# A change to a kernel

A Trainium2 kernel in Tile. Each change is traced through the code before it is run; then its result is given, and at the end why.

## The inputs

From the reference program:

~~~python
D_MODEL = 2048
BATCH = 1
SEQ = 256
DEPTH = 1
HEAD_DIM = 128
A_Q_HEADS = 8
A_KV_HEADS = 2
A_GROUP = A_Q_HEADS // A_KV_HEADS
A_HALF_WINDOW = 128
A_BLOCK = 128
B_PATTERNS = ((128, 1), (512, 4), (2048, 16))
B_N_GROUPS = len(B_PATTERNS)
B_HEADS_PER_GROUP = 4
B_HEADS = B_N_GROUPS * B_HEADS_PER_GROUP
B_BLOCK = 64
N_BUCKETS = 32
MAX_DISTANCE = 1024
N_BIAS_HEADS = A_Q_HEADS + B_HEADS
A_Q_W = A_Q_HEADS * HEAD_DIM
A_KV_W = A_KV_HEADS * HEAD_DIM
B_W = B_HEADS * HEAD_DIM
B_OUT_W = B_HEADS_PER_GROUP * HEAD_DIM
IN_PROJ_W = A_Q_W + 2 * A_KV_W + 3 * B_W + 2 * D_MODEL
D_FF = 11 * D_MODEL // 4
CONV_WIDTH = 3
PLE_DIM = 256
RMS_EPS = 1e-6
NEG_INF = -1e30
kernel_name = "hybrid_gated_window_dilated_encoder"
_drawn_inputs = setup_inputs
def setup_inputs(seed: int = 0) -> dict:
    key = jax.random.key(seed)
    ks = jax.random.split(key, 20)
    f32 = jnp.float32
    def nrm(k, shape, scale):
        return jax.random.normal(k, shape, f32) * scale
    def gain(k, shape):
        return 1.0 + 0.05 * jax.random.normal(k, shape, f32)
    return {
        "x": nrm(ks[0], (BATCH, SEQ, D_MODEL), 1.0),
        "p": nrm(ks[1], (DEPTH, BATCH, SEQ, PLE_DIM), 1.0),
        "rel_bias_table": nrm(ks[2], (N_BUCKETS, N_BIAS_HEADS), 0.5),
        "attn_norm": gain(ks[3], (DEPTH, D_MODEL)),
        "w_in": nrm(ks[4], (DEPTH, D_MODEL, IN_PROJ_W), D_MODEL ** -0.5),
        "sink_a": nrm(ks[5], (DEPTH, A_Q_HEADS), 0.5),
        "w_branch_a": nrm(ks[6], (DEPTH, A_Q_W, D_MODEL), A_Q_W ** -0.5),
        "w_branch_b": nrm(ks[7], (DEPTH, B_OUT_W, D_MODEL), B_OUT_W ** -0.5),
        "w_out": nrm(ks[8], (DEPTH, D_MODEL, D_MODEL), D_MODEL ** -0.5),
        "ffn_norm": gain(ks[9], (DEPTH, D_MODEL)),
        "w_ffn_gate": nrm(ks[10], (DEPTH, D_MODEL, D_FF), D_MODEL ** -0.5),
        "w_ffn_up": nrm(ks[11], (DEPTH, D_MODEL, D_FF), D_MODEL ** -0.5),
        "conv_w": nrm(ks[12], (DEPTH, CONV_WIDTH, D_FF), CONV_WIDTH ** -0.5),
        "conv_b": nrm(ks[13], (DEPTH, D_FF), 0.02),
        "w_ffn_down": nrm(ks[14], (DEPTH, D_FF, D_MODEL), D_FF ** -0.5),
        "ple_norm": gain(ks[15], (DEPTH, D_MODEL)),
        "w_ple_gate": nrm(ks[16], (DEPTH, D_MODEL, D_MODEL), D_MODEL ** -0.5),
        "w_ple_proj": nrm(ks[17], (DEPTH, PLE_DIM, D_MODEL), PLE_DIM ** -0.5),
        "final_norm": gain(ks[18], (D_MODEL,)),
    }
def setup_inputs(seed=0):
    import zlib
    import numpy as np
    out = dict(_drawn_inputs(seed))
    spreads = {}
    factors = {'attn_norm': 6.223, 'sink_a': 8.0, 'conv_b': 25.226, 'ple_norm': 54.928, 'ffn_norm': 6.725}
    for name, (base, spread) in spreads.items():
        noise = np.random.default_rng([zlib.crc32(name.encode()), seed]).standard_normal(out[name].shape)
        drawn = base * np.exp(spread * noise) if base else spread * noise
        out[name] = __import__('jax').numpy.asarray(drawn.astype(out[name].dtype))
    for name, factor in factors.items():
        out[name] = (out[name] * factor).astype(out[name].dtype)
    return out
~~~

## The kernel

This version passes the check below. Parts that the changes do not touch are left out, as marked.

~~~python
import math
from contextlib import ExitStack
import numpy as np
import concourse.bass as bass
import concourse.tile as tile
from concourse import mybir
from concourse._compat import with_exitstack
F32 = mybir.dt.float32
FR = mybir.dt.float32r
AF = mybir.ActivationFunctionType
ALU = mybir.AluOpType
AX = mybir.AxisListType
P = 128
T = 256
D = 2048
KC = D // P
HD = 128
QH, KVH = 8, 2
GRP = QH // KVH
HALF_A = 128
PATTERNS = ((128, 1), (512, 4), (2048, 16))
NG, HG = 3, 4
BH = NG * HG
NH = QH + BH
NBUCK = 32
# ... lines 26 to 32 stand in the diff
PIECE = 16
SUB = 8
AW = 3 * P
BW = T + 1
HALVES = [slice(t * P, (t + 1) * P) for t in range(2)]
TWINS = [slice(t, T, 2) for t in range(2)]
GELU_C = math.sqrt(2.0 / math.pi)
QA, KA, VA = 0, 8, 10
QB, KB, VB = 12, 24, 36
GA, GB = 48, 64
def _bucket(rel):
    half = NBUCK // 2
    exact = half // 2
    n = np.abs(rel)
    side = np.where(rel > 0, half, 0)
    nf = np.maximum(n, 1).astype(np.float64)
    large = exact + (np.log(nf / exact) / math.log(MAXD / exact) * (half - exact)).astype(np.int64)
    return side + np.where(n < exact, n, np.minimum(large, half - 1))
def _plan():
    def project(kind, i, n):
        jobs.append((kind, i, n))
    jobs = []
    for g in range(KVH):
        project("k", g, KA + g)
    for h in range(FIRST - KVH):
        project("q", h, QA + h)
    jobs.append(("v", (0, 1), (VA, VA + 1)))
    for h in range(FIRST - KVH, QH):
        project("q", h, QA + h)
    for j in range(HG):
        if j % 2 == 0:
            jobs.append(("v", (KVH + j, KVH + j + 1), (VB + j, VB + j + 1)))
        for g in range(NG):
            project("k", KVH + g * HG + j, KB + g * HG + j)
        far = [g * HG + j for g in range(1, NG)]
        jobs.append(("v", tuple(KVH + i for i in far), tuple(VB + i for i in far)))
        for g in range(NG):
            project("q", QH + g * HG + j, QB + g * HG + j)
    return jobs
# ... lines 72 to 92 stand in the diff
        stages[stage] = range(len(pieces), len(pieces) + len(items) // PIECE)
        for i in range(0, len(items), PIECE):
            pieces.append(("f", items[i:i + PIECE]))
    def quads(stage, n0, n1, pattern, k0=0):
        stages[stage] = range(len(pieces), len(pieces) + len(pattern))
        for i, c in enumerate(pattern):
            a, b = k0 + 2 * i, k0 + 2 * i + 1
            pieces.append((c, [(n0, a), (n1, a), (n1, b), (n0, b)]))
    def wide(stage, n, chunks):
        stages[stage] = range(len(pieces), len(pieces) + chunks // 4)
        for k in range(0, chunks, 4):
            pieces.append(("w", [(n, k + i) for i in range(4)]))
    a = [("w_in", k, j[2]) for k in range(KC) for j in _JOBS[:FIRST]]
    for _, _, n in _JOBS[FIRST:]:
# ... lines 107 to 127 stand in the diff
        pieces.append(("s", [(n0, 0), (n1, 0), (n1, 1), (n0, 1)]))
    quads("G0", ("w_ple_gate", 0), ("w_ple_gate", WIDE), ALT)
    for s in (2, 3):
        wide("G%d" % s, ("w_ple_gate", s * WIDE), KC)
    return pieces, stages
_PIECES, _STAGES = _pieces()
_NPIECES = len(_PIECES)
def _unit_list():
    units, of = [], []
    for p, (kind, _) in enumerate(_PIECES):
        if p == 0:
            cuts = [("n", a * P, b * P) for a, b in ((0, 3), (3, 7), (7, 11), (11, PIECE))]
# ... lines 140 to 146 stand in the diff
_UNITS, _UNITS_OF = _unit_list()
_FBLOCKS = [(u, o) for p, (kind, _) in enumerate(_PIECES) if kind == "f" for u in _UNITS_OF[p]
            for o in range((_UNITS[u][3] - _UNITS[u][2]) // P)]
# ... lines 150 to 155 stand in the diff
    const = ctx.enter_context(tc.tile_pool(name="const", bufs=1))
    wpool = ctx.enter_context(tc.tile_pool(name="wpool", bufs=1))
    big = ctx.enter_context(tc.tile_pool(name="big", bufs=1))
    dram = ctx.enter_context(tc.tile_pool(name="dram", bufs=1, space=bass.MemoryType.DRAM))
    ps = ctx.enter_context(tc.tile_pool(name="ps", bufs=1, space=bass.MemoryType.PSUM))
    sc = ctx.enter_context(tc.tile_pool(name="sc", bufs=2))
    BANK = {"M2": 0, "M3": 1, "M4": 2, "M1": 3, "M7": 4, "M5": 5, "M6": 6, "P22": 7}
    RING = {"acc": (0, 1, 2), "sp": (3, 4), "pt": (5, 6), "misc": (7,), "e": (0, 1, 2, 3, 5, 6, 4)}
    turns = {"acc": 1}
    def bank(which, *shape):
        if which in RING:
            n = turns.get(which, 0)
            turns[which] = n + 1
            which = RING[which][n % len(RING[which])]
        else:
            which = BANK[which]
        return ps.tile(list(shape) or [P, 2 * T], F32, name="bank", tag="b%d" % which, bufs=1)
    x = big.tile([P, KC, T], F32, name="x", tag="R1")
    cl = const.tile([P, 4 * KC + 4 * FC + QH], F32, name="cl")
    nc.scalar.dma_start(x[:, 0:1, :], xt[:, 0:1, :])
    nc.scalar.dma_start(cl[:, :KC], cols[:, :KC])
    ident = const.tile([P, P], F32, name="ident")
    ones = const.tile([P, P], F32, name="ones")
    nc.vector.memset(ones, 1.0)
# ... lines 180 to 182 left out
    nc.scalar.activation(warm, mhalf, AF.Tanh)
    idle = bank("misc", P, P)
    for _ in range(WARM):
        nc.tensor.matmul(idle, ones, ones, start=True, stop=True)
    def gain(i, n):
        return cl[:, i * KC + n:i * KC + n + 1]
    def tap(i, f):
        return cl[:, 4 * KC + i * FC + f:4 * KC + i * FC + f + 1]
    sinks = cl[:, 4 * KC + 4 * FC:]
    raws, made = {}, {}
    state = {"raw": 0, "unit": 0, "at": 0, "early": True,
             "u": RINGS["u"], "v": RINGS["v"]}
    def load(r, a=0, b=PIECE):
        if a == 0:
            raws[r] = wpool.tile([P, PIECE * P], F32, name="raw", bufs=3)
        nc.sync.dma_start(raws[r][:, a * P:b * P], wts[r][:, a * P:b * P])
        state["raw"] = r + 1
    def produce():
        u = state["unit"]
        p, kind, a, b = _UNITS[u]
# ... lines 203 to 209 stand in the diff
            nc.vector.tensor_tensor(q[2], q[2], q[0], op=ALU.subtract)
            nc.vector.tensor_tensor(q[3], q[3], q[2], op=ALU.subtract)
        src = raw[:, a:b]
        pool = wpool if ring == "u" else held["tok"]
# ... lines 214 to 227 stand in the diff
        while state["unit"] <= u:
            produce()
# ... lines 230 to 236 stand in the diff
        hi, lo = weights(u)
        w = slice(o * P, (o + 1) * P)
        nc.tensor.matmul(acc, hi[:, w], m, start=first, stop=False, skip_group_check=True)
        nc.tensor.matmul(acc[:, T:], lo[:, w], m[:, :T], start=False, stop=last, skip_group_check=True)
        state["at"] += 1
        if o == _LAST_OF[u]:
            drop(u)
    def product(i, moving, n, ring):
        acc = bank(ring)
        for k in range(n):
            run_due(i, k)
            block(acc, moving(k), k == 0, k == n - 1)
        return acc
    def value_product(i, paired):
        accs = [bank("acc") for _ in range(2)]
        for k in range(KC):
            run_due(i, k)
            u, o = _FBLOCKS[state["at"]]
            hi, lo = (w[:, o * P:(o + 2) * P] for w in weights(u))
            for t, acc in enumerate(accs):
                tokens = (TWINS if paired else HALVES)[t]
                xh, xl = (hs[:, k, c:c + T][:, tokens] for c in (0, T))
                nc.tensor.matmul(acc[:, :T], xh, hi, start=(k == 0), stop=False)
                nc.tensor.matmul(acc[:, :T], xh, lo, start=False, stop=False)
                nc.tensor.matmul(acc[:, :T], xl, hi, start=False, stop=(k == KC - 1))
            state["at"] += 2
            if o + 1 == _LAST_OF[u]:
                drop(u)
        return accs
    def thirds(acc, stationary, w, first, last):
        (sh, sl), (wh, wl) = stationary, w
        nc.tensor.matmul(acc, sh, wh, start=first, stop=False)
        nc.tensor.matmul(acc, sh, wl, start=False, stop=False)
        nc.tensor.matmul(acc, sl, wh, start=False, stop=last)
    def part(m, t):
        return [m[:, c + t * P:c + (t + 1) * P] for c in (0, T)]
    def quad_stage(stage, moving, combos=None, tags=("M2", "M3", "M4", "P22")):
        pieces = list(_STAGES[stage])
        accs, left = {}, {}
        held["accs"] = accs
        def acc(name):
            if name not in accs:
                accs[name] = bank(name)
                return accs[name], True
# ... lines 281 to 287 stand in the diff
            left[name] -= 1
            thirds(a, stationary, w, first, left[name] == 0)
        def cut(u, i):
            return [w[:, i * WIDE:(i + 1) * WIDE] for w in weights(u)]
        for i, p in enumerate(pieces):
# ... lines 293 to 299 stand in the diff
                    w = cut(us[c], n if c == 0 else 1 - n)
                    put(tags[2 * t + n], part((a, b)[c], t), w)
                drop(us[0])
                drop(us[1])
# ... lines 304 to 312 stand in the diff
                    if gone is not None:
                        drop(us[gone])
        return accs
    def wide_stage(stage, moving, names, joint=1):
        pieces = list(_STAGES[stage])
        accs = [bank(name) for name in names]
        alone = len(pieces) - joint
        for i, span in [(i, 1) for i in range(alone)] + [(alone, joint)]:
            g = 0
            for t in range(2):
                for c in range(4 * span):
                    run_due(stage, i, g)
                    g += 1
                    u = _UNITS_OF[pieces[i + c // 4]][c % 4 // 2]
                    w = [h[:, c % 2 * WIDE:(c % 2 + 1) * WIDE] for h in weights(u)]
                    k = 4 * i + c
                    thirds(accs[t], part(moving(k), t), w, k == 0, k == 4 * len(pieces) - 1)
                    if t and c % 2:
                        drop(u)
# ... lines 332 to 341 stand in the diff
            nc.vector.scalar_tensor_tensor(u, acc[:, :T], scale, t, op0=ALU.mult, op1=ALU.add)
        return u
    def halves(dst, src):
        nc.scalar.activation(dst[:, :T], src, AF.Copy)
        nc.vector.tensor_tensor(dst[:, T:], src, dst[:, :T].bitcast(F32), op=ALU.subtract)
    def gained(dst, src, g):
        nc.scalar.activation(dst[:, :T], src, AF.Copy, scale=g)
        nc.vector.scalar_tensor_tensor(dst[:, T:], src, g, dst[:, :T].bitcast(F32),
                                       op0=ALU.mult, op1=ALU.subtract)
# ... lines 351 to 357 stand in the diff
        nc.vector.tensor_scalar(v, s, 1.0 / D, EPS, op0=ALU.mult, op1=ALU.add)
        r = sc.tile([P, n], F32, name="rr", bufs=4)
# ... lines 360 to 373 stand in the diff
            rc[key] = root(sums(total, columns), len(columns))
            dg = diagonal(rc[key])
            at(i[1], spread, key, dg)
        at(i[0], ask)
    due, rt, rc, held = {}, {}, {}, {}
    def at(i, f, *a):
        due.setdefault(i, []).append((f, a))
    def run_due(*i):
        for f, a in due.pop(i, []):
            f(*a)
        if i[0] == "B0" and i[1] < 4:
            for k in range(2):
                run_due(NA + i[1], 2 * i[2] + k)
    att = ExitStack()
    ap_ = att.enter_context(tc.tile_pool(name="att", bufs=2))
    ya = big.tile([P, QH, 2 * T], FR, name="ya")
    yb = big.tile([P, HG, 2 * T], FR, name="yb")
    hs = big.tile([P, KC, 2 * T], FR, name="hs", tag="R0")
    tot = ap_.tile([P, T], F32, name="tot", bufs=1)
    oh = ap_.tile([NBUCK, 2 * T], F32, name="oh", tag="near", bufs=1)
    tb = sc.tile([NBUCK, NH], F32, name="tb", bufs=1)
    mk = ap_.tile([NH, 2 * T], F32, name="mk", tag="s1", bufs=2)
# ... lines 396 to 420 left out
    ready = done = 0
    for step in order:
        if len(step) == 3:
            produce()
        else:
            for k in range(*step):
                gained(hs[:, k, :], x[:, k, :], gain(0, k))
            ready = step[1]
# ... lines 429 to 442 left out
    rows = ap_.tile([NH, 2 * T], F32, name="rows", tag="s1", bufs=2)
    keep(nc.vector.tensor_tensor(rows, b, mk, op=ALU.add))
# ... lines 445 to 449 left out
    def bias(h0, n):
# ... lines 451 to 454 left out
        nc.sync.dma_start(dst, bass.AP(tensor=hold.tensor, offset=hold.offset + h0 * 2 * T,
                                       ap=lines + [[2 * T, n], [1, dst.shape[-1]]]))
    def view(a, offset, *dims):
        return bass.AP(tensor=a.tensor, offset=a.offset + offset, ap=[a.ap[0], *([step, n] for step, n in dims)])
    def paired(a, back=False):
        return view(a, T - 1, (-1, P), (-P, 2)) if back else view(a, 0, (1, P), (P, 2))
    def pairs(a):
        return view(a, 0, (2, P), (1, 2))
    qs, ks, vs = {}, {}, {}
    def thrice(out, stationary, moving, first=True, last=True):
# ... lines 465 to 522 left out
    def values(w, heads, y):
# ... lines 524 to 527 left out
        for g, (_, k) in enumerate(heads[1:]):
# ... lines 529 to 531 left out
        row = ya[:, y] if y < QH else yb[:, y - QH]
        hi, lo = row[:, :T], row[:, T:]
        if len(heads) == 1:
            ov = o[:, ::-1]
        else:
            ov, hi, lo = paired(o, True), pairs(hi), pairs(lo)
        nc.scalar.activation(hi, ov, AF.Copy)
        nc.vector.tensor_tensor(lo, ov, hi.bitcast(F32), op=ALU.subtract)
# ... lines 540 to 547 left out
    def after(job, i, acc, u=None):
        kind, n = job[0], job[1]
# ... lines 550 to 598 left out
    for i, job in enumerate(_JOBS):
        kind, n = job[:2]
        if i < FIRST:
            firsts[i] = gather(firsts[i], SCALE if kind == "q" else 1.0,
                               ap_.tile([P, T], F32, name="first", tag="k", bufs=7), keep)
            continue
        if i == FIRST:
            rms([(START, 6), (START, 12)], tot, 0, HALVES + TWINS)
            for c, (h0, h) in enumerate([(0, 4), (4, 4), (8, 4), (12, 4), (16, 4)]):
                at(((FIRST, 8), (START + 1, 8), (START + 3, 8), (START + 5, 8), (START + 7, 8))[c], bias, h0, h)
        if kind == "v":
            acc = value_product(i, n[0] >= KVH + HG)
        else:
            acc = product(i, lambda k: hs[:, k, :], KC, "acc")
        if i == FIRST:
            for e in range(FIRST):
                late = max(e - KVH, 0)
                at((START + late, 5 if late else 13), after, _JOBS[e], START, None, firsts[e])
            at((START, 13), after, job, START, acc)
        else:
            after(job, i, acc)
    held["out"] = "M1"
    cut = [slice(n * WIDE, (n + 1) * WIDE) for n in range(4)]
    def open_tok():
        att.close()
        held["tok"] = ctx.enter_context(tc.tile_pool(name="tok", bufs=1))
# ... lines 625 to 641 stand in the diff
            finish(t, n, held["accs"][names[2 * t + n]])
        at((stage, last, 0), first)
# ... lines 644 to 657 stand in the diff
        nc.vector.tensor_tensor(f[:, 1], f[:, 0], x11, op=ALU.subtract)
        nc.vector.tensor_tensor(f[:, 3], x12, f[:, 1], op=ALU.subtract)
        s = tok.tile([P, 2, 4, P], FR, name="S", tag="S%d" % tag)
        nc.scalar.activation(s[:, 0], f, AF.Copy)
        nc.vector.tensor_tensor(s[:, 1], f, s[:, 0].bitcast(F32), op=ALU.subtract)
# ... lines 663 to 669 stand in the diff
    def turn_back(which, pair, dst, src, scale):
        p = bank(which, P, 2, T)
        for k in range(2):
            for t in range(2):
                nc.tensor.transpose(p[:, k, t * P:(t + 1) * P], src(t)[:, k * P:(k + 1) * P], ident)
        if scale is None:
            d = dst[:, 2 * pair:2 * pair + 2]
            nc.scalar.activation(d[:, :, :T], p, AF.Copy, scale=0.5)
            nc.vector.scalar_tensor_tensor(d[:, :, T:], p, 0.5, d[:, :, :T].bitcast(F32),
                                           op0=ALU.mult, op1=ALU.subtract)
        else:
            for k in range(2):
                gained(dst[:, 2 * pair + k, :], p[:, k], gain(scale, 2 * pair + k))
    def merged_pair(which, pair, c):
        turn_back(which, pair, held["merged"], lambda t: c[t][:, pair % 2 * T:(pair % 2 + 1) * T], None)
    def merged_turns(stage, j, c):
        for i, when in enumerate(((stage, 0, 3), (stage, 1, 1))):
            at(when, merged_pair, "P22", 2 * j + i, c)
    def halved(r):
# ... lines 689 to 711 stand in the diff
        for half, (stage, y, names) in enumerate((("ba%d" % j, ya, ("M1", "M6")), ("bb%d" % j, yb, ("M7", "M5")))):
            accs = wide_stage(stage, lambda k: y[:, k, :], names)
            for t in range(2):
                m = c[t][:, cut[half]]
                nc.vector.scalar_tensor_tensor(m, m, 1.0, accs[t], op0=ALU.add, op1=ALU.mult)
                if half:
                    nc.vector.tensor_tensor(c[t][:, cut[0]], c[t][:, cut[0]], m, op=ALU.add)
        merged_turns("B%d" % (j + 1) if j < 3 else "D0", j, c)
    xr = big.tile([P, 2, D], F32, name="xr", tag="ya")
    def load_rows(n):
        nc.sync.dma_start(xr[:, :, cut[n]], xrow[:, :, cut[n]])
    def residual(stage, s, moving, key, square):
        wide = slice(2 * s * WIDE, 2 * (s + 1) * WIDE)
        def ready():
            for t in range(2):
                nc.vector.tensor_tensor(xr[:, t, wide], xr[:, t, wide], held["c"][t], op=ALU.add)
        def finish(t, n, a):
            r = xr[:, t, cut[2 * s + n]]
            nc.vector.tensor_tensor(r, r, a, op=ALU.add)
# ... lines 731 to 737 stand in the diff
        q = sc.tile([P, 2], F32, name="rs")
        nc.vector.tensor_tensor(q, held["ssq"][:, 0], held["ssq"][:, 1], op=ALU.add)
        return root(q, 2)
    for n in range(4):
        at(("D0", n + 1, 0), load_rows, n)
    at(("D0", 2, 4), combine, "merged", held["merged"], 6, 2)
    held["ssq"] = sc.tile([P, 2, 2], F32, name="ssq")
    residual("D0", 0, lambda k: held["merged"][:, k, :], "merged", True)
# ... lines 746 to 820 stand in the diff
    gains = last[:, 2 * D:]
    nc.sync.dma_start(gains, gainrow)
    for pair, which in enumerate(("M2", "M3", "M4", "P22")):
        at(("pp0", 0, 4 + pair), rows_pair, which, 4 + pair, pl, 2)
# ... lines 825 to 840 stand in the diff
        for e in range(4):
            at(("pp%d" % s, 0, 2 * e + 2), lambda e: project(e // 2, e % 2, held["accs"][names[e]]), e)
        quad_stage("pp%d" % s, Rows, tags=names)
        run_due("pp%d" % s, 0, 8)
    ssq = sc.tile([P, 2, 4], F32, name="ssq3", bufs=1)
    def ple(t, n, a, c):
        r = xr[:, t, cut[n]]
        nc.scalar.activation(c, a, AF.Tanh, scale=held["rp"][:, t:t + 1])
        nc.vector.scalar_tensor_tensor(c, c, 1.0, ph[:, t, cut[n]], op0=ALU.add, op1=ALU.mult)
        nc.vector.tensor_tensor(r, r, c, op=ALU.add)
        nc.scalar.activation(c, r, AF.Square, accum_out=ssq[:, t, n:n + 1])
        nc.vector.tensor_tensor(r, r, gains[:, cut[n]], op=ALU.mult)
    def first_rows(t, n, a):
        c = held["c"][t][:, cut[n]]
        nc.vector.tensor_tensor(c, a, c, op=ALU.add)
        ple(t, n, c, c)
    quads("G0", lambda k: pl[:, k, :], lambda i: combos["pl", i], first_rows)
    c = outputs()
    for a, t in zip(wide_stage("G2", lambda k: pl[:, k, :], ("M1", "M7")), range(2)):
        ple(t, 2, a, c[t][:, cut[0]])
    accs = wide_stage("G3", lambda k: pl[:, k, :], ("M5", "M6"), 2)
    known = sc.tile([P, 2], F32, name="known", bufs=1)
    nc.vector.tensor_reduce(known, ssq[:, :, :3], axis=AX.X, op=ALU.add)
    nc.vector.tensor_scalar(known, known, D * EPS, None, op0=ALU.add)
    for t in range(2):
        ple(t, 3, accs[t], c[t][:, cut[1]])
        v = sc.tile([P, 1], F32, name="v3")
        nc.vector.tensor_scalar(v, ssq[:, t, 3:], known[:, t:t + 1], 1.0 / D, op0=ALU.add, op1=ALU.mult)
        r = sc.tile([P, 1], F32, name="r3")
        nc.gpsimd.tensor_tensor(r, v, mhalf[:, :1], op=ALU.pow)
        for n in range(4):
            row = xr[:, t, cut[n]]
# ... lines 873 to 878 left out
def _layout(inputs):
# ... lines 880 to 882 left out
    wts = np.empty((_NPIECES, P, PIECE * P), f)
    for i, (kind, items) in enumerate(_PIECES):
# ... lines 885 to 888 left out
        wts[i] = np.concatenate(cols, axis=1)
# ... lines 890 to 892 left out
    pt = np.asarray(inputs["p"])[0, 0].T.reshape(2, P, T).transpose(1, 0, 2)
# ... lines 894 to 911 left out
def kernel(**inputs):
# ... lines 913 to 916 left out
    for name, a in _layout(inputs).items():
        a = np.ascontiguousarray(a)
        arrays[f"in_{name}"] = a
        args.append(nc.dram_tensor(f"in_{name}", a.shape, mybir.dt.from_np(a.dtype), kind="ExternalInput").ap())
    args.append(nc.dram_tensor("out_0", (P, 2, D), F32, kind="ExternalOutput").ap())
# ... lines 922 to 926 left out
~~~

## The check

Each version is built for the chip and then run in the instruction-level simulator with its race detector on. The run must end, and the outputs must be finite and agree with the reference within bounds. A version can fail by a data race, a semaphore race, a deadlock, NaN or inf, wrong values, a read of memory that it has not written, or a refusal by the build. The simulator fills memory that was never written with NaN and refuses most reads of bytes that still belong to an earlier tile. Tile gives a tile its slot at its first write; tiles of one tag take their slots in the order in which the code first writes them, while other ready work may be reordered; a deadlock over slots is found when the kernel is built.

## Change 1, to the kernel above

~~~diff
--- before.py
+++ after.py
@@ -26,7 +26,6 @@
 MAXD = 1024
 FF = 11 * D // 4
 FC = FF // P
-FHALF = FC // 2
 EPS = 1e-6
 NEG = -1e30
 SCALE = HD ** -0.5
@@ -72,21 +71,15 @@
 FIRST = 7
 START = FIRST + 1
 WARM = 9
-JOINT = 4
 WIDE = 2 * T
 _JOBS = _plan()
 NA = len(_JOBS)
 ALT = "SsSsSsSs"
-DOWN = "SsSsSsSsSss"
-STANDARD = "s" * 8
-def _ffn(half):
-    jobs = []
-    for f in range(FHALF + 1):
-        if f < FHALF:
-            jobs.append(("g", half * FHALF + f))
-        if f:
-            jobs.append(("u", half * FHALF + f - 1))
-    return jobs
+FIRST_GATES = "ssssSsSs"
+OUTPUT = "SdSdSdSd"
+MLP = "SSdsdSds"
+DOWN = ("SSsSsSsSssss", "SSsSsSsSss")
+MLP_GROUPS = (range(0, 6), range(6, 11))
 def _pieces():
     pieces, stages = [], {}
     def blocks(stage, items):
@@ -107,21 +100,17 @@
         a += [("w_in", k, c) for k in range(KC) for c in (n if isinstance(n, tuple) else (n,))]
     blocks("A", a)
     for j in range(4):
-        quads("B%d" % j, ("w_in", GA * P + j * WIDE), ("w_in", GB * P + j * WIDE), ALT if j else STANDARD)
+        quads("B%d" % j, ("w_in", GA * P + j * WIDE), ("w_in", GB * P + j * WIDE), ALT if j else FIRST_GATES)
         wide("ba%d" % j, ("w_branch_a", j * WIDE), QH)
         wide("bb%d" % j, ("w_branch_b", j * WIDE), HG)
     for s in range(2):
-        quads("D%d" % s, ("w_out", 2 * s * WIDE), ("w_out", (2 * s + 1) * WIDE), ALT)
-    for half in range(2):
-        names = {"g": "w_ffn_gate", "u": "w_ffn_up"}
-        jobs = [(names[kind], f) for kind, f in _ffn(half)]
-        joint = 0 if half else JOINT
-        e = [(name, k, f) for k in range(KC) for name, f in jobs[:joint]]
-        e += [(name, k, f) for name, f in jobs[joint:] for k in range(KC)]
-        blocks("E%d" % half, e)
+        quads("D%d" % s, ("w_out", 2 * s * WIDE), ("w_out", (2 * s + 1) * WIDE), OUTPUT)
+    for half, groups in enumerate(MLP_GROUPS):
+        for g in groups:
+            quads("E%d" % g, ("w_ffn_gate", g * WIDE), ("w_ffn_up", g * WIDE), MLP)
         for s in range(2):
             quads("F%d%d" % (half, s), ("w_ffn_down", 2 * s * WIDE), ("w_ffn_down", (2 * s + 1) * WIDE),
-                  DOWN, half * FHALF)
+                  DOWN[half], 4 * groups[0])
     for s in range(2):
         stages["pp%d" % s] = [len(pieces)]
         n0, n1 = ("w_ple_proj", 2 * s * WIDE), ("w_ple_proj", (2 * s + 1) * WIDE)
@@ -140,7 +129,7 @@
         elif kind == "S":
             cuts = [("n", 0, WIDE), ("n", 2 * WIDE, 4 * WIDE), ("T13", 0, 2 * WIDE), ("T24", 2 * WIDE, 4 * WIDE)]
         else:
-            cuts = [("n", 0, 2 * WIDE), ("n", 2 * WIDE, 4 * WIDE)]
+            cuts = [("n", 0, 2 * WIDE), ("d" if kind == "d" else "n", 2 * WIDE, 4 * WIDE)]
         of.append(list(range(len(units), len(units) + len(cuts))))
         units += [(p, *cut) for cut in cuts]
     return units, of
@@ -150,6 +139,7 @@
 _LAST_OF = {u: o for u, o in _FBLOCKS}
 _EARLY = [0] + list(np.cumsum([_LAST_OF[u] + 1 for u in range(40)]))
 RINGS = {"u": 6, "v": 2}
+HELD_TAGS = ({"act": (1, 2, 0, 3, 4), "next": (1, 2, 0)}, {"act": (3, 4, 0, 1, 2), "next": (3, 4, 0, 1)})
 @with_exitstack
 def _encoder(ctx: ExitStack, tc, xt, pt, xrow, cols, gainrow, table, onehot, mask, ident_in, wts, out):
     nc = tc.nc
@@ -203,7 +193,7 @@
         while state["raw"] < min(p + 3, _NPIECES):
             load(state["raw"])
         raw = raws[p]
-        ring = "u" if kind == "n" else "v"
+        ring = "u" if kind in "nd" else "v"
         if kind == "T13":
             q = [raw[:, i * WIDE:(i + 1) * WIDE] for i in range(4)]
             nc.vector.tensor_tensor(raw[:, :2 * WIDE], raw[:, WIDE:3 * WIDE], raw[:, :2 * WIDE], op=ALU.subtract)
@@ -214,14 +204,19 @@
         hi = pool.tile([P, b - a], FR, name=ring + "h", bufs=RINGS[ring])
         lo = pool.tile([P, b - a], FR, name=ring + "l", bufs=RINGS[ring])
         nc.scalar.activation(hi, src, AF.Copy)
-        nc.vector.tensor_tensor(lo, src, hi.bitcast(F32), op=ALU.subtract)
+        if kind == "d":
+            nc.scalar.activation(lo, src, AF.Copy, scale=-1.0)
+            nc.gpsimd.dma_start(lo, wts[p][:, a:b], accum_op=ALU.add)
+        else:
+            nc.vector.tensor_tensor(lo, src, hi.bitcast(F32), op=ALU.subtract)
         made[u] = (hi, lo)
         state["unit"] = u + 1
         state[ring] -= 1
     def pump():
         while not state["early"] and state["unit"] < len(_UNITS):
             p, kind = _UNITS[state["unit"]][:2]
-            if state["u" if kind == "n" else "v"] <= 0 or kind != "n" and "tok" not in held:
+            ring = "u" if kind in "nd" else "v"
+            if state[ring] <= 0 or ring == "v" and "tok" not in held:
                 break
             produce()
     def weights(u):
@@ -230,7 +225,7 @@
         return made[u]
     def drop(u):
         del made[u]
-        state["u" if _UNITS[u][1] == "n" else "v"] += 1
+        state["u" if _UNITS[u][1] in "nd" else "v"] += 1
         pump()
     def block(acc, m, first, last):
         u, o = _FBLOCKS[state["at"]]
@@ -281,7 +276,7 @@
             return accs[name], False
         for p in pieces:
             kind = _PIECES[p][0]
-            for name in (list(tags) * 2 if kind == "s" else ["M1", "M7", "M5", "M6", "M2", "M3", "M4"]):
+            for name in (list(tags) * 2 if kind in "sd" else ["M1", "M7", "M5", "M6", "M2", "M3", "M4"]):
                 left[name] = left.get(name, 0) + 1
         def put(name, stationary, w):
             a, first = acc(name)
@@ -293,7 +288,7 @@
             kind = _PIECES[p][0]
             us = _UNITS_OF[p]
             a, b = moving(2 * i), moving(2 * i + 1)
-            if kind == "s":
+            if kind in "sd":
                 for g in range(8):
                     run_due(stage, i, g)
                     t, n, c = g // 4, g // 2 % 2, g % 2
@@ -304,9 +299,10 @@
             else:
                 s = combos(i)
                 sums = [(s[:, 0, e], s[:, 1, e]) for e in range(4)]
+                plain = [("M2", part(b, 0), 1, 1, None), ("M3", sums[3], 1, 0, 1)]
+                mixed = [("M7", sums[2], 2, 1, None), ("M5", sums[0], 2, 0, 2), ("M6", sums[1], 3, 0, None)]
                 for g, (name, stationary, u, c, gone) in enumerate((
-                        ("M1", part(a, 0), 0, 0, 0), ("M7", sums[2], 2, 1, None), ("M5", sums[0], 2, 0, 2),
-                        ("M6", sums[1], 3, 0, None), ("M2", part(b, 0), 1, 1, None), ("M3", sums[3], 1, 0, 1),
+                        ("M1", part(a, 0), 0, 0, 0), *(plain + mixed if i else mixed + plain),
                         ("M4", part(b, 1), 3, 1, 3))):
                     run_due(stage, i, g)
                     put(name, stationary, cut(us[u], c))
@@ -332,10 +328,10 @@
         return accs
     keep = tc.keep_in_program_order
     def gather(acc, scale=1.0, u=None, keep=lambda ins: ins):
-        t = sc.tile([P, T], F32, name="t")
+        t = ap_.tile([P, T], F32, name="t")
         keep(nc.scalar.activation(t, acc[:, T:], AF.Copy, scale=scale))
         if u is None:
-            u = sc.tile([P, T], F32, name="u")
+            u = ap_.tile([P, T], F32, name="u")
         if scale == 1.0:
             nc.vector.tensor_tensor(u, acc[:, :T], t, op=ALU.add)
         else:
@@ -351,7 +347,7 @@
     def sums(total, columns):
         s = bank("misc", P, len(columns))
         for c, tokens in enumerate(columns):
-            nc.tensor.matmul(s[:, c:c + 1], total[:, tokens], ones[:, :1], start=True, stop=True)
+            keep(nc.tensor.matmul(s[:, c:c + 1], total[:, tokens], ones[:, :1], start=True, stop=True))
         return s
     def root(s, n):
         v = sc.tile([P, n], F32, name="rv")
@@ -360,14 +356,14 @@
         nc.gpsimd.tensor_tensor(r, v, mhalf[:, :n], op=ALU.pow)
         return r
     def diagonal(r):
-        dg = sc.tile([P, T], F32, name="rdg", bufs=1)
+        dg = ap_.tile([P, T], F32, name="rdg", bufs=1)
         for t in range(2):
             nc.vector.tensor_scalar(dg[:, t * P:(t + 1) * P], ident, r[:, t:t + 1], None, op0=ALU.mult)
         return dg
     def spread(key, dg):
         b = bank("misc", P, T)
         nc.tensor.matmul(b, ones, dg, start=True, stop=True)
-        rt[key] = sc.tile([P, T], F32, name="rms", bufs=1)
+        rt[key] = ap_.tile([P, T], F32, name="rms", bufs=1)
         nc.scalar.activation(rt[key], b, AF.Copy)
     def rms(i, total, key, columns=HALVES):
         def ask():
@@ -625,17 +621,16 @@
     def outputs():
         held["c"] = [held["tok"].tile([P, 2 * WIDE], F32, name="c", tag="c%d" % (t + 1)) for t in range(2)]
         return held["c"]
-    def row_sums(stage, last, finish, strassen=True, ready=None):
+    def row_sums(stage, last, finish, ready=None):
         names = ("M2", "M3", "M4", "P22")
         def first():
             c = outputs()
-            if strassen:
-                a = held["accs"]
-                nc.scalar.activation(c[0][:, cut[0]], a["M1"], AF.Copy)
-                nc.vector.tensor_tensor(c[0][:, cut[1]], a["M6"], c[0][:, cut[0]], op=ALU.add)
-                nc.vector.tensor_tensor(c[1][:, cut[0]], a["M7"], c[0][:, cut[1]], op=ALU.add)
-                nc.vector.tensor_tensor(c[0][:, cut[1]], a["M5"], c[0][:, cut[1]], op=ALU.add)
-                nc.vector.tensor_tensor(c[1][:, cut[1]], a["M5"], c[1][:, cut[0]], op=ALU.add)
+            a = held["accs"]
+            nc.scalar.activation(c[0][:, cut[0]], a["M1"], AF.Copy)
+            nc.vector.tensor_tensor(c[0][:, cut[1]], a["M6"], c[0][:, cut[0]], op=ALU.add)
+            nc.vector.tensor_tensor(c[1][:, cut[0]], a["M7"], c[0][:, cut[1]], op=ALU.add)
+            nc.vector.tensor_tensor(c[0][:, cut[1]], a["M5"], c[0][:, cut[1]], op=ALU.add)
+            nc.vector.tensor_tensor(c[1][:, cut[1]], a["M5"], c[1][:, cut[0]], op=ALU.add)
             if ready:
                 ready()
         def end(t, n):
@@ -644,14 +639,14 @@
         for t in range(2):
             for n in range(2):
                 at((stage, last, 2 * (2 * t + n + 1)), end, t, n)
-    def quads(stage, moving, combos, finish, strassen=True, ready=None):
+    def quads(stage, moving, combos, finish, ready=None):
         last = len(_STAGES[stage]) - 1
-        row_sums(stage, last, finish, strassen, ready)
+        row_sums(stage, last, finish, ready)
         quad_stage(stage, moving, combos)
         run_due(stage, last, 8)
     def sums_of(u, tag):
         tok = held["tok"]
-        f = tok.tile([P, 4, P], F32, name="cmb")
+        f = tok.tile([P, 4, P], F32, name="cmb", tag="cc")
         x11, x21, x12, x22 = (u[:, k, t * P:(t + 1) * P] for k in range(2) for t in range(2))
         nc.vector.tensor_tensor(f[:, 0], x21, x22, op=ALU.add)
         nc.vector.tensor_tensor(f[:, 2], x11, x21, op=ALU.subtract)
@@ -663,7 +658,7 @@
         return s
     combos = {}
     def combine(key, m, pair, tag):
-        u = held["tok"].tile([P, 2, T], F32, name="pair", bufs=2)
+        u = held["tok"].tile([P, 2, T], F32, name="ut")
         both = m[:, 2 * pair:2 * pair + 2].bitcast(F32)
         nc.vector.tensor_tensor(u, both[:, :, :T], both[:, :, T:], op=ALU.add)
         combos[key, pair] = sums_of(u, tag)
@@ -689,23 +684,22 @@
         h = sc.tile([P, 2], F32, name="rh")
         nc.vector.tensor_scalar(h, r[:, :2], 0.5, None, op0=ALU.mult)
         return h
-    at(("B0", 4, 0), open_tok)
-    for i in range(0, 8, 2):
-        at(("B0", 4 + i // 2, 4), combine, "hs", hs, i, i // 2)
+    at(("B0", 3, 0), open_tok)
+    for i, when in ((4, (3, 1)), (6, (3, 6)), (0, (5, 2)), (2, (7, 2))):
+        at(("B0", *when), combine, "hs", hs, i, i // 2)
     rh = halved(rc[0])
     for j in range(4):
         def gated(t, n, a):
             c = held["c"][t][:, cut[n]]
-            if j:
-                nc.vector.tensor_tensor(c, a, c, op=ALU.add)
-                a = c
+            nc.vector.tensor_tensor(c, a, c, op=ALU.add)
+            a = c
             nc.scalar.activation(c, a, AF.Tanh, scale=rh[:, t:t + 1])
         if j == 1:
             at(("ba1", 0, 0), combine, "merged", held["merged"], 0, 4)
         if j == 3:
             at(("B3", 2, 4), combine, "merged", held["merged"], 2, 0)
             at(("B3", 4, 4), combine, "merged", held["merged"], 4, 1)
-        quads("B%d" % j, lambda k: hs[:, k, :], lambda i: combos["hs", i], gated, j > 0)
+        quads("B%d" % j, lambda k: hs[:, k, :], lambda i: combos["hs", i], gated)
         if j == 0:
             held["merged"] = big.tile([P, KC, 2 * T], FR, name="merged", tag="R1")
         c = held["c"]
@@ -731,7 +725,7 @@
             if n and square:
                 nc.scalar.activation(held["c"][t], xr[:, t, wide], AF.Square,
                                      accum_out=held["ssq"][:, s, t:t + 1])
-        quads(stage, moving, lambda i: combos[key, i], finish, True, ready)
+        quads(stage, moving, lambda i: combos[key, i], finish, ready)
     def rows_pair(which, pair, dst, scale):
         turn_back(which, pair, dst, lambda t: xr[:, t, pair * T:(pair + 1) * T], scale)
     def rows_root():
@@ -746,75 +740,111 @@
     hf = big.tile([P, KC, 2 * T], FR, name="hf", tag="R0")
     for pair, when in enumerate((("D1", 0, 2), ("D1", 0, 5), ("D1", 1, 0), ("D1", 1, 3))):
         at(when, rows_pair, "P22", pair, hf, 1)
+    at(("D1", 1, 2), combine, "hf", hf, 0, 3)
+    at(("D1", 2, 4), combine, "hf", hf, 1, 4)
     residual("D1", 1, lambda k: held["merged"][:, k, :], "merged", True)
-    for pair, which in enumerate(("M2", "M3", "M4", "P22")):
-        at(("E0", 2 + pair), rows_pair, which, 4 + pair, hf, 1)
-    def norm_columns():
-        at(("E0", 11), spread, 1, diagonal(rows_root()))
-    at(("E0", 8), norm_columns)
+    def rows_scale():
+        held["r1"] = rows_root()
+        held["r1"] = (held["r1"], halved(held["r1"]))
+    def rows_combine(stage, pairs, tags, when):
+        for pair, tag, i in zip(pairs, tags, when):
+            at((stage, *i), combine, "hf", hf, pair, tag)
+    mlp_pairs = [i for i, c in enumerate(MLP) if c == "S"]
+    for pair, when in enumerate((("E0", 0, 2), ("E0", 0, 5), ("E0", 1, 0), ("E0", 1, 3))):
+        at(when, rows_pair, "P22", 4 + pair, hf, 1)
+    at(("E0", 4, 0), rows_scale)
+    at(("E0", 2, 4), combine, "hf", hf, 5, 0)
     def activation_row(k):
-        k %= FHALF
-        tile, k = (held["act"][0], k) if k < 16 else (held["act"][1], k - 16) if k < 20 else (held["act"][2], k - 20)
-        return tile[:, k, :]
-    def mlp(kind, n, acc):
-        tok = held["tok"]
-        if kind == "g":
-            if n % 2 == 0:
-                held["gw"] = tok.tile([P, 4, T], F32, name="gw", tag="c%d" % (n // 2 % 2 + 1))
-            c, w = (held["gw"][:, 2 * (n % 2) + i] for i in range(2))
-            u = gather(acc)
-            nc.vector.tensor_tensor(u, u, rt[1], op=ALU.mult)
-            nc.vector.tensor_scalar(c, u, tap(1, n), tap(3, n), op0=ALU.mult, op1=ALU.add)
-            nc.vector.scalar_tensor_tensor(c[:, 1:], u[:, :-1], tap(0, n), c[:, 1:], op0=ALU.mult, op1=ALU.add)
-            nc.vector.scalar_tensor_tensor(c[:, :-1], u[:, 1:], tap(2, n), c[:, :-1], op0=ALU.mult, op1=ALU.add)
-            nc.scalar.activation(w, c, AF.Square)
-            nc.vector.tensor_scalar(w, w, 0.044715, 1.0, op0=ALU.mult, op1=ALU.add)
-            nc.vector.tensor_tensor(w, w, c, op=ALU.mult)
-            nc.scalar.activation(w, w, AF.Tanh, scale=GELU_C)
-            nc.vector.scalar_tensor_tensor(c, w, 1.0, c, op0=ALU.add, op1=ALU.mult)
-            held["gelu", n] = c
-        else:
-            if n % 2 == 0:
-                held["pair"] = tok.tile([P, 2, T], F32, name="pair", bufs=2)
-            u = gather(acc, u=held["pair"][:, n % 2])
-            nc.vector.scalar_tensor_tensor(u, u, 0.5, rt[1], op0=ALU.mult, op1=ALU.mult)
-            nc.vector.tensor_tensor(u, u, held.pop(("gelu", n)), op=ALU.mult)
-            halves(activation_row(n), u)
-            pair = n % FHALF // 2
-            if n % 2 and DOWN[pair] == "S":
-                combos["act", pair] = sums_of(held["pair"], pair // 2)
-    for half in range(2):
+        i = k // 16 if k < 20 else 2
+        return held["act"][i][:, k - (0, 16, 20)[i], :]
+    def turned(n, pair, c):
+        p = bank("P22", P, 2, T)
+        for k in range(2):
+            for t in range(2):
+                at_ = n * WIDE + pair * T + k * P
+                nc.tensor.transpose(p[:, k, t * P:(t + 1) * P], c[t][:, at_:at_ + P], ident)
+        u = held["tok"].tile([P, 2, T], F32, name="ut" if n else "gt", bufs=1 if n else 2)
+        nc.scalar.activation(u, p, AF.Copy)
+        return u
+    def mixer(f, g):
+        c = held["tok"].tile([P, 2, T], F32, name="cc")
+        for k in range(2):
+            nc.scalar.activation(c[:, k], g[:, k], AF.Identity, scale=tap(1, f + k), bias=tap(3, f + k))
+            nc.vector.scalar_tensor_tensor(c[:, k, 1:], g[:, k, :-1], tap(0, f + k), c[:, k, 1:],
+                                           op0=ALU.mult, op1=ALU.add)
+            nc.vector.scalar_tensor_tensor(c[:, k, :-1], g[:, k, 1:], tap(2, f + k), c[:, k, :-1],
+                                           op0=ALU.mult, op1=ALU.add)
+        nc.scalar.activation(g, c, AF.Square, scale=math.sqrt(0.044715))
+        nc.vector.scalar_tensor_tensor(g, g, 1.0, c, op0=ALU.add, op1=ALU.mult)
+        nc.scalar.activation(g, g, AF.Tanh, scale=GELU_C)
+        nc.vector.scalar_tensor_tensor(c, g, 1.0, c, op0=ALU.add, op1=ALU.mult)
+        return c
+    def mixed(half, k, c, u):
+        nc.vector.tensor_tensor(u, u, c, op=ALU.mult)
+        for i in range(2):
+            row = activation_row(k + i)
+            if i == 0:
+                both = bass.AP(tensor=row.tensor, offset=row.offset, ap=[row.ap[0], [2 * T, 2], [1, 2 * T]])
+                nc.scalar.activation(both[:, :, :T], u, AF.Copy)
+                nc.vector.tensor_tensor(both[:, :, T:], u, both[:, :, :T].bitcast(F32), op=ALU.subtract)
+        if k // 2 in held["early"]:
+            combos["act", k // 2] = sums_of(u, held["early"][k // 2])
+    def group_turns(half, g, stage, c):
+        k = 4 * (g - MLP_GROUPS[half][0])
+        got = {}
+        def gate(pair):
+            got[pair] = turned(0, pair, c)
+            if pair == 0:
+                got["c"] = mixer(4 * g, got[0])
+        def up(pair):
+            u = turned(1, pair, c)
+            mixed(half, k + 2 * pair, got["c"], u)
+            if pair == 0:
+                got["c"] = mixer(4 * g + 2, got[1])
+        for f, pair, when in ((gate, 0, (0, 3)), (gate, 1, (0, 6)), (up, 0, (1, 1)), (up, 1, (1, 5))):
+            at((stage, *when), f, pair)
+    for half, groups in enumerate(MLP_GROUPS):
+        n_down = len(DOWN[half])
+        down_pairs = [i for i, c in enumerate(DOWN[half]) if c == "S"]
+        tags = HELD_TAGS[half]
+        held["early"] = dict(zip(down_pairs, tags["act"][:2]))
         held["act"] = [big.tile([P, 16, 2 * T], FR, name="act", tag="R1"),
                        big.tile([P, 4, 2 * T], FR, name="act1", tag="yb"),
-                       held["tok"].tile([P, 2, 2 * T], FR, name="act2")]
-        jobs = _ffn(half)
-        joint = 0 if half else JOINT
-        stage = "E%d" % half
-        accs = [bank(which) for which in ("M1", "M5", "M6", "M7")[:joint]]
-        for k in range(KC if joint else 0):
-            run_due(stage, k)
-            for a in accs:
-                block(a, hf[:, k, :], k == 0, k == KC - 1)
-        for (kind, n), a in zip(jobs, accs):
-            mlp(kind, n, a)
-        turns["e"] = 0
-        for kind, n in jobs[joint:]:
-            mlp(kind, n, product(stage, lambda k: hf[:, k, :], KC, "e"))
+                       held["tok"].tile([P, 4, 2 * T], FR, name="act2")]
         if half:
-            pr = held["tok"].tile([P, 2, T], F32, name="pair", bufs=2)
-            nc.scalar.dma_start(pr, pt)
-            ph_, pl_ = ([sc.tile([P, T], FR, name=name) for _ in range(2)] for name in ("t", "u"))
-            for k in range(2):
-                nc.scalar.activation(ph_[k], pr[:, k], AF.Copy)
-                nc.vector.tensor_tensor(pl_[k], pr[:, k], ph_[k].bitcast(F32), op=ALU.subtract)
+            held["act_before"] = None
+        for g in groups:
+            def scaled(t, n, a):
+                c = held["c"][t][:, cut[n]]
+                nc.vector.tensor_tensor(c, a, c, op=ALU.add)
+                nc.scalar.activation(c, c, AF.Copy, scale=held["r1"][n][:, t:t + 1])
+            quads("E%d" % g, lambda k: hf[:, k, :], lambda i: combos["hf", i], scaled)
+            group_turns(half, g, "E%d" % (g + 1) if g != groups[-1] else "F%d0" % half, held["c"])
+        def late(pair, tag):
+            u = held["tok"].tile([P, 2, T], F32, name="ut")
+            rows = [activation_row(2 * pair + i).bitcast(F32) for i in range(2)]
+            for i in range(2):
+                nc.vector.tensor_tensor(u[:, i], rows[i][:, :T], rows[i][:, T:], op=ALU.add)
+            combos["act", pair] = sums_of(u, tag)
+        for pair, tag, when in zip(down_pairs[2:], tags["act"][2:], ((0, 0), (2, 0), (4, 0))):
+            at(("F%d0" % half, *when), late, pair, tag)
+        if half:
             held["ssq"] = sc.tile([P, 2, 2], F32, name="ssq")
         residual("F%d0" % half, 0, activation_row, "act", half)
         if half:
+            pr = held["tok"].tile([P, 2, T], F32, name="ut")
+            nc.scalar.dma_start(pr, pt)
+            ph_, pl_ = (held["tok"].tile([P, 2, T], FR, name="pw", tag="gt", bufs=2) for _ in range(2))
+            nc.scalar.activation(ph_, pr, AF.Copy)
+            nc.vector.tensor_tensor(pl_, pr, ph_.bitcast(F32), op=ALU.subtract)
             pl = big.tile([P, KC, 2 * T], FR, name="pl", tag="R0")
             for pair, when in enumerate((("F11", 0, 2), ("F11", 0, 5), ("F11", 1, 0), ("F11", 1, 3))):
                 at(when, rows_pair, "P22", pair, pl, 2)
-            at(("F11", 2, 4), combine, "pl", pl, 0, 0)
-            at(("F11", 4, 4), combine, "pl", pl, 2, 1)
+            at(("F11", 2, 4), combine, "pl", pl, 0, tags["next"][0])
+            at(("F11", 4, 4), combine, "pl", pl, 2, tags["next"][1])
+        else:
+            for pair, tag, when in zip(mlp_pairs, tags["next"], ((2, 4), (4, 4), (6, 4))):
+                at(("F01", *when), combine, "hf", hf, pair, tag)
         residual("F%d1" % half, 1, activation_row, "act", half)
     last = big.tile([P, 6 * 2 * WIDE], F32, name="last", tag="R1")
     ph = last[:, :2 * D].rearrange("p (t c) -> p t c", t=2)
@@ -825,16 +855,16 @@
     def ple_root():
         held["rp"] = halved(rows_root())
     at(("pp1", 0, 0), ple_root)
-    at(("pp1", 0, 4), combine, "pl", pl, 4, 2)
-    at(("G0", 1, 4), combine, "pl", pl, 6, 3)
+    at(("pp1", 0, 4), combine, "pl", pl, 4, HELD_TAGS[1]["next"][2])
+    at(("G0", 1, 4), combine, "pl", pl, 6, HELD_TAGS[1]["next"][3])
     names = ("M1", "M6", "M7", "M5")
     class Rows:
         def __init__(self, k):
             self.k = k
         def __getitem__(self, i):
             c = i[1]
-            h = (ph_, pl_)[c.start >= T][self.k]
-            return h[:, c.start % T:c.start % T + P]
+            h = (ph_, pl_)[c.start >= T]
+            return h[:, self.k, c.start % T:c.start % T + P]
     for s in range(2):
         def project(t, n, a):
             nc.scalar.activation(ph[:, t, cut[2 * s + n]], a, AF.Copy, scale=0.5)
~~~

### Trace

1. The diff in order, no judgement.
- Constants: `FHALF`, `JOINT`, `_ffn` go. New patterns are `FIRST_GATES`, `OUTPUT`, `MLP`, a `DOWN` pair and `MLP_GROUPS`.
- `_pieces`: B0, D and E/F pieces are redrawn, and a kind "d" appears.
- `produce`, `pump`, `drop`: "d" uses ring u, and `lo` comes from a negated copy plus an accumulating gpsimd DMA.
- `quad_stage`: "d" runs as "s", and the product order changes for i > 0.
- `gather`, `diagonal`, `spread`: tiles move from `sc` to `ap_`; `sums` matmuls are kept in order.
- `row_sums`/`quads`: always Strassen. `cmb` takes tag `cc`, `pair` becomes `ut`.
- B0: `open_tok` moves to (3,0), with combines at (3,1), (3,6), (5,2), (7,2).
- MLP: row-form products, transposes through P22, `mixer`, `mixed`, `late`, tags from `HELD_TAGS`, `act2` of four rows.
- `pr`, `ph_`, `pl_` move to `ut`/`gt`; `Rows` indexes `[:, k, ...]`.

2. Counts. `MLP` has 8 letters, so 16 chunks = KC. `DOWN[0]` has 12, so 24 chunks = 6 groups × 4. `DOWN[1]` has 10, so 20 chunks = 5 × 4. 24 + 20 = 44 = FC, and 11 × 512 = 5632 columns. `activation_row` maps 0..15, 16..19 and 20..23 to tiles of 16, 4 and 4 rows. All in bounds.

3. Kind "d". The cut is `("d", 2 * WIDE, 4 * WIDE)`, columns 1024..2047. `hi` is the rounded source and `lo` starts as the rounded negative, -hi. The DMA adds `wts[p][:, a:b]`, the very columns loaded into `raw`, so lo = src - hi. Could the DMA run before the copy? Both write the tile `lo`, and Tile orders write after write; the matmul waits on the DMA. Is it legal? The Trainium skill's DMA page allows accumulate and cast only on the gpsimd path, which is the engine used, and a float32r destination counts as a cast. One DMA names each destination element once. T13/T24 alter only `raw` of "S" pieces, never DRAM.

4. Space, in bytes per partition. big: 32768 + 32768 + 16384 + 8192 = 90112. wpool: 24576 + 49152 = 73728. tok now: v ring 16384, c 8192, S0..S4 20480, cc 2048, ut 2048, gt 4096, act2 8192 = 61440. Before it had act2 4096, cmb 2048 and pair 4096, so 55296; growth 6144. `sc` loses t and u (4096), rdg and rms (2048): 6144. Net zero, so the passing code's room covers it. With about 2.1 KB of const the total is near 227400, which stands above 208 KiB and below 224 KiB (229376). So the descriptor scratch must be small by a setting in lines left out. Does the new gpsimd DMA find room there? Its transfer has 128 partition rows of 4 KiB. The ring size is in unseen lines, so this stays a residual risk of a refusal, not a finding.

5. `open_tok` at ("B0",3,0). `run_due` pops that entry first, then `run_due(NA + 3, 0)` and on to slot 15. If attention work sat at NA+3 it would touch a closed pool. The scheduling of that work is in lines left out. The printed lines place nothing at NA+3. `rc` stays in `sc`, so `rh` survives; `rt[1]` is no longer read.

6. B0 combos. S pieces are 4 and 6; their combines at (3,1) and (3,6) precede them. Pairs 0 and 2 come at (5,2) and (7,2) for B1, on S0 and S1. `pump` stops at a v unit until tok exists, and the first T13 is in piece 4. `first` at (7,0) follows the last S piece, so M1, M5, M6, M7 are complete. `gated` then adds c for j = 0 as well.

7. Product order. For i > 0: M1, M2, M3, M7, M5, M6, M4. Unit 1 drops after M3, unit 2 after M5, unit 3 after M4; each unit is used before its drop. At i = 0, u2 is made while u1 is held: u1 is in one of the 6 u slots, u2 in one of the 2 v slots. With "SS", piece 0's T units are dropped before piece 1 needs its own. No cycle over slots.

8. Sums tags through half 0. Merged uses S4, S0, S1, S2. hf pair 0 goes to S3 at (D1,1,2). hf pair 1 goes to S4 at (D1,2,4), after D1 piece 0 read merged pair 0. hf pair 5 goes to S0 at (E0,2,4), before piece 5. Early act pairs 0, 1 take S1, S2. `late` at (F00,0,0) puts pair 3 on S0 after E5; pairs 5 and 7 take S3, S4 at (2,0), (4,0). F01 writes S1 at (2,4), S2 at (4,4) and S0 at (6,4), after pieces 0, 1 and 3 read them.

9. Half 1: hf on S1, S2, S0; act early on S3, S4, last read in F01 pieces 5 and 7; late on S0, S1, S2. pl takes S3 at (F11,2,4), S4 at (F11,4,4), S0 at (pp1,0,4), S1 in G0. Each previous reader is earlier.

10. Is P22 overwritten while it accumulates? Turns sit at (0,3), (0,6), (1,1), (1,5). S pieces never name P22; its first use is piece 2, g = 6, in E and F stages. In D1 and B1..B3 piece 1 reaches it at g = 6, while the turns end by (1,3).

11. Tag `cc`, one slot. gate(0) fills it at (0,3); up(0) reads it in `mixed`, then `sums_of` may take it, then `mixer` takes it anew; up(1) reads at (1,5). `late` at (0,0) and (2,0) lies outside these spans. `gt` has two slots for pairs 0 and 1. `ut` is consumed inside each call, and `pr` is read before the F11 combines.

12. Values. c holds gate in columns 0..511 and up in 512..1023; `at_` = n·512 + pair·256 + k·128 matches. Row scales are r for gate and r/2 for up, replacing the 0.5. Square with scale sqrt(0.044715), then (g+1)·c and the tanh, gives the same GELU. `mixed` writes rows k and k+1 with step 2T; k is even and the tile bounds 16 and 20 are even, so the pair stays inside one tile. `rows_scale` at (E0,4,0) precedes `scaled` at piece 7, and `rh` has two slots for r1 and the later rp.

13. Weighing. No printed line yields a certain fault. The riskiest new access is the accumulating DMA into `lo`, closed by its issue on gpsimd and by Tile's order on `lo`; its ring space is the doubt, a build refusal if it fell. Second is the earlier `att.close()`. The forecast is a pass.

Verdict before the run: it passes the check (chance of passing: 70 in 100).

### Result

The version passed the check.

## Why change 1 passed

A near version deadlocked:

~~~text
DeadlockException: Deadlock detected!
Tile bank_8384 (needed by I-8385, InstMatmult from kernel.py::765) is waiting for a slot of tag 'b7' of pool 'ps' (bufs=1); all of that tag's slots are held by bank_8344.
Tile ut_8349 (needed by I-8350, InstActivation from kernel.py::767) is waiting for a slot of tag 'ut' (without tag= or offset=, a tile's tag is its name) of pool 'tok' (bufs=1); all of that tag's slots are held by ut_8330.
Tile cmb_8333 (needed by I-8335, InstTensorTensor from kernel.py::652) is waiting for a slot of tag 'cc' of pool 'tok' (bufs=1); all of that tag's slots are held by cc_8272.
[cut]
~~~

From that version to this one:

~~~diff
--- before.py
+++ after.py
@@ -827,6 +827,9 @@
                 nc.vector.tensor_tensor(u[:, i], rows[i][:, :T], rows[i][:, T:], op=ALU.add)
             combos["act", pair] = sums_of(u, tag)
-        for pair, tag, when in zip(down_pairs[2:], tags["act"][2:], ((0, 0), (1, 0), (2, 0))):
+        for pair, tag, when in zip(down_pairs[2:], tags["act"][2:], ((0, 0), (2, 0), (4, 0))):
             at(("F%d0" % half, *when), late, pair, tag)
+        if half:
+            held["ssq"] = sc.tile([P, 2, 2], F32, name="ssq")
+        residual("F%d0" % half, 0, activation_row, "act", half)
         if half:
             pr = held["tok"].tile([P, 2, T], F32, name="ut")
@@ -835,7 +838,4 @@
             nc.scalar.activation(ph_, pr, AF.Copy)
             nc.vector.tensor_tensor(pl_, pr, ph_.bitcast(F32), op=ALU.subtract)
-            held["ssq"] = sc.tile([P, 2, 2], F32, name="ssq")
-        residual("F%d0" % half, 0, activation_row, "act", half)
-        if half:
             pl = big.tile([P, KC, 2 * T], FR, name="pl", tag="R0")
             for pair, when in enumerate((("F11", 0, 2), ("F11", 0, 5), ("F11", 1, 0), ("F11", 1, 3))):
~~~

The tightest place is the pair of one-slot tags `cc` and `ut`. `mixer` fills `cc` at (0,3) and (1,1). Its readers are the `mixed` calls at (1,1) and (1,5), and each first needs a fresh `ut` from `turned`. `sums_of` also takes `cc`, through `name="cmb", tag="cc"`. A `late` call between those points therefore closes a cycle.

The near version had `late` at (1,0). The message matches: `cmb_8333` waits for `cc_8272`, whose reader needs `ut_8349`. That waits for `ut_8330`, which only the writes of `cmb` can free. `bank_8384` waits on b7 behind `bank_8344`, likely the transposes that the blocked `ut_8349` copy must read.

`((0, 0), (2, 0), (4, 0))` puts every `late` before the first `mixer` or after the last `mixed`. The rule is Tile's first-write order within a tag, from the check's text.

The near diff also moves `ph_, pl_` behind `residual("F%d0" % half, ...)`. They take both `gt` slots and are last read in the pp stages. Ahead of F10, where the near version had them, they would starve its `gate` turns (by the code alone; the message as printed names no `gt`).

The trace in hindsight. Step 11 decided it. It set the spans of `cc` and placed `late` at (0,0) and (2,0) outside them, which is exactly what the near run breaks. It did not state that `ph_` and `pl_` fill both `gt` slots until the pp stages, so that risk was left unclosed; their place after F10 closes it. The byte sums recount: 61440 against 55296 in `tok`, 6144 out of `sc`. Step 4 left the room for the accumulating DMA open, and step 5 the attention work near `att.close()`; both rested on left-out lines. The pass settles both for this build and simulator run, not for the chip.

To carry over. When callbacks scheduled by stage and piece share one-slot tags, list each tile's first write and last read in code order, and check that no other user of the tag falls between them, above all one holding a second tag that the reader needs.
